# A change to a kernel

A Trainium2 kernel in raw Bass. Each change is traced through the code before it is run; then its result is given, and at the end why.

## The inputs

From the reference program:

~~~python
D_MODEL = 1024
BATCH = 1
SEQ = 256
DEPTH = 2
N_A_LAYERS = DEPTH // 2
N_B_LAYERS = DEPTH - N_A_LAYERS
CONV_WIDTH = 31
FOX_HEADS = 16
FOX_HEAD_DIM = D_MODEL // FOX_HEADS
MEM_LEN = 256
MEM_HEADS = 4
MEM_HEAD_DIM = D_MODEL // MEM_HEADS
D_FF = 4 * D_MODEL
Q_BLOCK = 128
RMS_EPS = 1e-6
LN_EPS = 1e-5
DEPTH_2 = 1
GLA_HEADS = 4
GLA_DK = D_MODEL // 16
GLA_DV = D_MODEL // 8
GLA_LOWRANK = 16
GLA_TAU = 16.0
GLA_CHUNK = 64
MOBA_HEADS = 4
MOBA_DH = 128
MOBA_BLOCK = 256
MOBA_TOPK = 3
MOBA_QCHUNK = 32
NUM_BUCKETS = 32
MAX_DISTANCE = 128
MAX_EXACT = NUM_BUCKETS // 2
D_FF_2 = 2816
FFN_RES = 0.5
EPS = 1e-6
N_MOD = 9
GLA_QK_W = GLA_HEADS * GLA_DK
GLA_V_W = GLA_HEADS * GLA_DV
MOBA_W = MOBA_HEADS * MOBA_DH
IN_SIZES = (GLA_QK_W, GLA_QK_W, GLA_V_W, GLA_LOWRANK, GLA_V_W, MOBA_W, MOBA_W, MOBA_W, D_MODEL, D_MODEL)
IN_WIDTH = sum(IN_SIZES)
_drawn_inputs = setup_inputs
def setup_inputs(seed=0):
    out = dict(first_inputs(seed))
    for name, value in second_inputs(seed + 1).items():
        if name != "x":
            out[name + "_2"] = value
    return out
def setup_inputs(seed=0):
    import zlib
    import numpy as np
    out = dict(_drawn_inputs(seed))
    spreads = {}
    factors = {'norm_mix_g': 2.958,
     'norm_mem_g': 8.0,
     'norm_memsrc_g': 8.0,
     'conv_pw1_b': 7.222,
     'conv_dw_b': 3.766,
     'conv_ln_g': 2.925,
     'conv_ln_b': 8.0,
     'kv_norm_g': 5.936,
     'b_ada_2': 6.522,
     'norm_ff1_2': 7.2,
     'norm_mix_2': 4.668,
     'b_gla_lr_2': 8.0,
     'gla_norm_2': 8.0,
     'rel_bias_2': 4.323,
     'norm_ff2_2': 7.532}
    for name, (base, spread) in spreads.items():
        noise = np.random.default_rng([zlib.crc32(name.encode()), seed]).standard_normal(out[name].shape)
        drawn = base * np.exp(spread * noise) if base else spread * noise
        out[name] = __import__('jax').numpy.asarray(drawn.astype(out[name].dtype))
    for name, factor in factors.items():
        out[name] = (out[name] * factor).astype(out[name].dtype)
    return out
~~~

## The kernel

This version passes the check below. Parts that the changes do not touch are left out, as marked.

~~~python
from contextlib import ExitStack
import numpy as np
import concourse.bass as bass
from concourse import mybir
F32 = mybir.dt.float32
F32R = mybir.dt.float32r
BF16 = mybir.dt.bfloat16
ACT = mybir.ActivationFunctionType
ALU = mybir.AluOpType
AX = mybir.AxisListType
P = 128
D = 1024
T = 256
KT = D // P
PAIRS = KT // 2
TT = T // P
# ... lines 17 to 20 left out
TAPS = 31
PAD = TAPS - 1
HEADS = 16
# ... lines 24 to 38 left out
DIRECT = ["pw2"]
# ... lines 40 to 51 left out
NCOL = _at
class Stage:
    def __init__(self, name, kind, chunks, elems, per_acc=1):
        self.name, self.kind, self.chunks, self.elems, self.per_acc = name, kind, chunks, elems, per_acc
        self.accs = chunks // per_acc
        self.native = name in NATIVE
def plan():
    full = KT * 256
    seq = [
# ... lines 61 to 66 left out
        Stage("foxk2", "cols", 1, full), Stage("foxq2", "cols", 1, full), Stage("foxv2", "rows", 1, full),
        Stage("foxk3", "cols", 1, full), Stage("foxq3", "cols", 1, full), Stage("foxv3", "rows", 1, full),
# ... lines 69 to 75 stand in the diff
    ring = acc = low = 0
    begun = {True: 0, False: 0}
    for s in seq:
        s.ring, s.base, s.acc_base, s.low_base = ring, begun[s.native], acc, low
# ... lines 80 to 89 left out
TILEWISE = [name for name in RESIDUALS if name not in OPEN]
LAST = PAIRS - 1
WHOLE = ["branch"]
FOX_BETWEEN = {0: [("q1", 0), ("q1", 1)], 1: [("v1", 0)], 2: [("v1", 1)], 3: [("k2", 0), ("k2", 1)],
               4: [("q2", 0), ("q2", 1)], 5: [("v2", 0)], 6: [("v2", 1)], 7: [("k3", 0), ("k3", 1)],
               8: [("q3", 0), ("q3", 1)], 9: [("v3", 0)], 10: [("v3", 1)]}
# ... lines 96 to 101 stand in the diff
assert all(s.ring % RING == s.base % RING for s in PLAN)
def ring_of(n):
    s = next(s for s in PLAN if not s.native and s.base <= n < s.base + s.chunks)
    return s.ring + n - s.base
NORMS = [("mix0", 0), ("mem", 0), ("memq0", 1), ("ff0", 1), ("fox", 2), ("memq1", 1),
         ("ff1", 1), ("ffa", 1), ("mixn", 1), ("ffb", 1), ("final2", 0)]
# ... lines 108 to 119 stand in the diff
def elems_of(n):
    return next(s.elems for s in PLAN if not s.native and s.base <= n < s.base + s.chunks)
# ... lines 122 to 127 left out
    return sum(STAGE[n].accs for n in names[:names.index(stage)])
def norm_index(name):
    return [n for n, _ in NORMS].index(name)
def norm_base(name):
    return PAIRS * sum(k for _, k in NORMS[:norm_index(name)])
def head_base(name):
    i = [a[0] for a in ATTENTIONS].index(name)
    return sum(a[1] for a in ATTENTIONS[:i]), sum(a[2] for a in ATTENTIONS[:i])
# ... lines 136 to 139 left out
def program(nc, dram, out):
    ctx = ExitStack()
    with ctx:
# ... lines 143 to 155 left out
        hA = place("hA", [P, KT, 2 * T], F32R)
        tsum = place("tsum", [P, 2, 2, T])
        aux = place("aux", [P, 2, 2, T])
# ... lines 159 to 161 left out
        cols = place("cols", [P, NCOL])
        mod = place("mod", [P, N_MOD * KT])
        cact = place("cact", [P, D])
        ones = place("ones", [P, P])
        ident = place("ident", [P, P])
# ... lines 167 to 169 left out
        small = place("small", [P, 4, TT * HEADS])
# ... lines 171 to 173 left out
        def phased(name, shape, kb, dt=F32):
            return place(name, shape, dt, at=region + int(kb * KB))
        hid = phased("hid", [P, KF, 2 * T], 0, F32R)
        hM = phased("hM", [P, KT, 2 * T], 0, F32R)
# ... lines 178 to 193 left out
        hB = phased("hB", [P, KT, 2 * T], 0, F32R)
# ... lines 195 to 207 left out
        inT = phased("inT", [P, 16, T], 0)
# ... lines 209 to 221 left out
        glrT = phased("glrT", [32, T], 62.5)
        o_gla = phased("o_gla", [P, G_HEADS, T], 48)
        toep = phased("toep", [P, G_HEADS, 3 * P], 42)
        mo = phased("mo", [P, 2, D], 16, F32R)
        prob2 = phased("prob2", [P, 2, TT, T], 54)
        probT2 = phased("probT2", [P, 2, TT, T], 58)
        assert region + 64 * KB <= nc.sbuf_usable_end, (region + 64 * KB, nc.sbuf_usable_end)
        def pb(name, shape):
# ... lines 230 to 232 left out
        turned = pb("turned", [P, TT, T])
        stat = pb("stat", [P, 2, T])
# ... lines 235 to 237 left out
        def S(name):
            if name not in sems:
                sems[name] = ctx.enter_context(nc.semaphore(name))
            return sems[name]
# ... lines 242 to 251 left out
        def groups(eng, n_chunks, body, unroll=RING, lead=0, tail=0, begun=0):
            first = lead
            last = max(first, (n_chunks - tail) // unroll * unroll)
            if last - first < 2 * unroll:
                first = last = begun
            for c in range(begun, first):
                body(c, c)
            if last > first:
                with eng.Fori(first // unroll, last // unroll) as i:
                    for k in range(unroll):
# ... lines 262 to 268 stand in the diff
        ROOT_AT = SUMS_AT + 1
        IN_TILE = [4, 6, 0, 2, 8, 10, 12, 14]
# ... lines 271 to 274 left out
        def _(sp):
            sp.dma_start(x[:], dram["xT"]).then_inc(S("x_loaded"), 16)
            sp.dma_start(cols[:], dram["cols"]).then_inc(S("cols_loaded"), 16)
            sp.dma_start(ones[:], dram["ones"]).then_inc(S("ones_loaded"), 16)
# ... lines 279 to 321 left out
        def _(pe):
# ... lines 323 to 380 left out
            def open_part(name, h, c, p, ready, after=None):
# ... lines 382 to 387 left out
                for kt in (2 * p, 2 * p + 1):
                    for sem, value in ready.get(kt, []):
                        pe.wait_ge(sem, value)
                    for j in range(2):
                        at = kt * 2 * P + j * P
# ... lines 393 to 399 left out
                if p == PAIRS - 1:
# ... lines 401 to 407 stand in the diff
                    slot = (st.base + known) % RING
                    kt_all = list(range(KT)) if half is None else list(range(half * PAIRS, (half + 1) * PAIRS))
                    begins, ends = half in (None, 0), half in (None, 1)
                    if pair is not None:
                        kt_all, begins, ends = [2 * pair, 2 * pair + 1], pair == 0, pair == PAIRS - 1
                    if st.per_acc == 1:
                        a, known_a, q = c, known, 0
                    else:
                        q = known % st.per_acc
                        a, known_a = None, known // st.per_acc
# ... lines 418 to 426 left out
                    if tilewise and st.kind == "cols":
# ... lines 428 to 470 left out
                def part(c, p):
# ... lines 472 to 478 left out
                    if p == PAIRS - 1:
                        mm.then_inc(S("chunk_done"), 1)
                        if after:
# ... lines 482 to 490 stand in the diff
                    for c in range(st.chunks):
                        body(c, c)
# ... lines 493 to 497 left out
            def pair_ready(base):
                ready = {2 * p: [(S("norm_lo"), base + p + 1)] for p in range(PAIRS)}
                for i, name in enumerate(TILED_OPERANDS):
                    if base == norm_base(name):
                        ready[KT - 2], ready[KT - 1] = [(S("tile_lo"), i + 1)], [(S("norm_lo"), base + PAIRS)]
                for i, name in enumerate(SINGLE):
                    if base == norm_base(name):
                        ready[0], ready[1] = [(S("first_lo"), i + 1)], [(S("norm_lo"), base + 1)]
# ... lines 506 to 516 stand in the diff
                    for j in range(2):
                        if tilewise and j == 0:
                            pe.wait_ge(S("tile_sq"), TILED_NORMS.index(name) + 1)
                        elif tilewise:
# ... lines 521 to 528 stand in the diff
                                                  start=False, stop=p == PAIRS - 1 and j == 1, skip_group_check=True)
                    mm.then_inc(S("norm_stat"), 1)
            def stat_read(q):
                pe.wait_ge(S("norm_var"), q)
            def keep_clock(n):
# ... lines 534 to 551 stand in the diff
                norm_sums(norm, [LAST], filler=10)
                if norm != "final2":
                    keep_clock(40)
            def attention(name, q, k, v, prob, probT, extra, dh, ready, leads=(), between={}, values_ready={}):
                _, n_heads, n_groups = next(a for a in ATTENTIONS if a[0] == name)
                b, gb = head_base(name)
                per_group = n_heads // n_groups
                causal = extra is not None
                def scores(h):
                    for sem, value in ready.get(h, []):
# ... lines 562 to 592 left out
                def values(h):
                    pe.wait_ge(S("att_turned"), b + h + 1)
                    for sem, value in values_ready.get(h, []):
                        pe.wait_ge(sem, value)
                    g = h // per_group
                    if h % per_group == 0 and gb + g >= 1:
                        pe.wait_ge(S("att_lo"), gb + g)
                    weights = probT[:, h % 2, :, :].rearrange("p a t -> p (a t)")
                    off = (h * dh) % P
                    rows = min(dh, P)
                    for dt in range(max(1, dh // P)):
                        for kt in range(TT):
                            first, at = queries(kt)
                            mm = nc.tensor.matmul(stat[off:off + rows, dt, first:T],
                                                  v(kt, h * dh + dt * P, rows), weights[:, at + first:at + T],
                                                  start=kt == 0, stop=kt == TT - 1, skip_group_check=True)
                    mm.then_inc(S("att_out"), 1)
# ... lines 610 to 616 left out
                for h in range(n_heads):
                    turn(h)
                    if h + 2 < n_heads:
                        scores(h + 2)
# ... lines 621 to 632 stand in the diff
                if c in (3, 4):
                    norm_sums("mem", [2 * c - 6, 2 * c - 5])
# ... lines 635 to 658 left out
            native("memk1", mem_h[1], {kt: (S("mem_h"), KT + kt + 1) for kt in range(KT)},
                   after=lambda c: ln_mean() if c == 2 else ln_squares([0, 1]) if c == 3 else None)
# ... lines 661 to 669 stand in the diff
            def fox_chunk(name):
                ready = pair_ready(nb) if name == "k0" else pair_ready(nb + PAIRS) if name == "q0" else None
                return linear(f"fox{name}", hB if name[0] == "q" else hA, ready, steps=True)[1]
            _, fox_gates = linear("foxf", hA, None, steps=True)
# ... lines 674 to 701 left out
                    open_part("foxo", fo_tile, c, p, fo_ready)
            def kept(name):
# ... lines 704 to 706 left out
            attention("fox", fq, fk, lambda kt, at, n: fv[:, kt, at:at + n], prob1, probT1, fox_bias, 64, scores_ready,
                      leads=[lambda: fox_chunk("k1")(0, 0, 0), None, lambda: fox_chunk("k1")(0, 0, 1)],
                      between={h: (lambda h=h: fox_between(h)) for h in range(HEADS)},
# ... lines 710 to 723 stand in the diff
                    pe.wait_ge(S("gla_exp"), i - 1)
# ... lines 725 to 760 left out
            def gla_sums():
                pe.wait_ge(S("gla_sq"), 1)
                pe.wait_ge(S("gla_exp"), NL + 1)
                for i in range(2):
# ... lines 765 to 785 stand in the diff
                else:
                    behind_mixing("incols")(c)
            def behind_mixing(stage):
                def after(c):
# ... lines 790 to 798 left out
                    elif stage == "ingates" and c == VALUES_AT:
                        gla_values()
# ... lines 801 to 807 stand in the diff
                gate_chunk(c, c)
# ... lines 809 to 813 left out
            attention("moba", inT[:, 8:12, :], inT[:, 12:16, :],
# ... lines 815 to 821 stand in the diff
                return hl.rearrange("p (s t) -> p s t", s=2)
            linear("branch", branch_tile, {0: [(S("gla_lo"), 1)], 4: [(S("att_lo"), gb + 1)], 5: [(S("att_lo"), gb + 2)],
                                  6: [(S("att_lo"), gb + 3)], 7: [(S("att_lo"), gb + 4)]})
            residual("out", hM, {c: [(S("branch_lo"), c + 1)] for c in range(KT)}, "ffb")
            linear("gu2", hA, pair_ready(norm_base("ffb")))
            residual("dn2", hid, {c: [(S("gu2_lo"), c + 1)] for c in range(KF2)}, "final2")
        @block.scalar
        def _(act):
            def wait(sem, value):
                act.wait_ge(S(sem), value)
            def direct_hi(st, c):
                act.wait_ge(direct_loaded[c], 16)
                nc.scalar.activation(wsplit[:, c, 0, :], direct[:, c, 1, :], ACT.Copy).then_inc(S("w_hi"), 1)
# ... lines 835 to 849 left out
            def linear(name, post=None, flush=None, width=T, steps=False, late=False, split=True):
                st = STAGE[name]
                def body(c, known):
                    if st.per_acc == 1:
                        if name not in RESIDUALS + WHOLE:
                            low(st, c, known, width)
                        if post:
                            post(c, known)
                    elif known % st.per_acc == 0 and post:
                        post(known // st.per_acc, known // st.per_acc)
                    if st.base + known + RING < N_CHUNKS and split and not (late and known == st.chunks - 1):
                        split_hi(st, c + RING, known + RING)
                if steps:
                    return body
                if st.per_acc == 1 and name != "pw1":
                    groups(act, st.chunks, body, lead=RING, tail=RING)
                else:
                    for c in range(st.chunks):
                        body(c, c)
                if flush:
                    flush()
            def norm_squares(name, src, ready, pairs=range(PAIRS)):
                q = norm_index(name)
# ... lines 873 to 881 stand in the diff
                for c in range(st.chunks):
                    n = st.base + c
                    wait("native_done", n + 1)
                    nc.scalar.activation(dest(c), acc[:, n % 2, :, 0:T], ACT.Copy).then_inc(S("memory_kept"), 1)
                    if after:
                        after(c)
            def inverse_root(sem, n, src, r, scale=1.0, bias=0.0):
                nc.scalar.activation(r, src, ACT.Ln, scale=scale, bias=bias).then_inc(S(sem), 1)
                wait(sem, n + 1)
# ... lines 891 to 897 stand in the diff
                else:
                    inverse_root("norm_root", 2 * q, stat[:, 0, :], root_of(name), 1 / D, col("rms_eps"))
            def norm_hi(name, dest, which=0, shift=None, pairs=range(PAIRS)):
                nb = norm_base(name) + PAIRS * which
                for p in pairs:
                    single = p == 0 and which == 0 and name in SINGLE
                    if shift is None and not single:
                        wait("norm_h", nb + p + 1)
                        nc.scalar.activation(dest[:, 2 * p:2 * p + 2, 0:T], tsum[:, p % 2, :, :],
                                             ACT.Copy).then_inc(S("norm_hi"), 1)
# ... lines 908 to 928 left out
            def residual(name, norm_name, dests, shift=None):
                st = STAGE[name]
                def ready(p):
                    return x_ready(name, p)
# ... lines 933 to 939 stand in the diff
                            if j == 0:
                                wait("tile_h", TILED_OPERANDS.index(norm_name) + 1)
                            else:
                                wait("norm_h", norm_base(norm_name) + PAIRS)
                            nc.scalar.activation(dests[0][:, kt, 0:T], tsum[:, LAST % 2, j, :],
                                                 ACT.Copy).then_inc(S("norm_hi" if j else "tile_hi"), 1)
                        if j == 0:
                            wait("x_tile", TILEWISE.index(name) + 1)
# ... lines 948 to 954 stand in the diff
                        last_tiles()
# ... lines 956 to 1010 left out
                tiles = 2 if name.startswith("mem") else 1
# ... lines 1012 to 1023 left out
                    nc.scalar.activation(dest(g * tiles, tiles), stat[:, 0:tiles, :], ACT.Copy).then_inc(S("att_hi"), 1)
# ... lines 1025 to 1046 left out
            def memory_attention(layer, prob, probT, dest):
                chunk = linear(f"memq{layer}", steps=True)
                attention(f"mem{layer}", 1 / 16, prob, probT, lambda at, n: dest[:, at:at + n, 0:T],
                          leads=[lambda: (chunk(0, 0), chunk(1, 1)), lambda: chunk(2, 2), lambda: chunk(3, 3)])
# ... lines 1051 to 1203 left out
            wait("chunk_done", s.base + s.chunks)
# ... lines 1205 to 1210 stand in the diff
                if i >= 1:
# ... lines 1212 to 1223 stand in the diff
                    behind_mixing("incols")(c, known)
            def behind_mixing(stage):
                def post(c, known):
# ... lines 1227 to 1248 left out
            gate_chunk = linear("ingates", post=behind_mixing("ingates"), steps=True)
            for c in range(ROOT_AT):
                gate_chunk(c, c)
            def gla_hi():
                wait("gla_o", 1)
                nc.scalar.activation(hA[:, 0:4, 0:T], o_gla[:], ACT.Copy).then_inc(S("gla_hi"), 1)
            attention("moba", float(P) ** -0.5, prob2, probT2,
# ... lines 1256 to 1262 stand in the diff
                nc.scalar.activation(gates[:, c, :, :], gates[:, c, :, :], ACT.Sigmoid).then_inc(S("gate_ready"), 1)
# ... lines 1264 to 1272 left out
        def _(dve):
            V = nc.vector
            def wait(sem, value):
                dve.wait_ge(S(sem), value)
# ... lines 1277 to 1293 left out
                    V.tensor_tensor(dst, t, spread(rstd[:], 2), ALU.mult).then_inc(S("acc_summed"), 1)
                    return
                V.tensor_tensor(dst, acc[:, par, :, 0:width], lowp[:, :, 0:width], ALU.add).then_inc(S("acc_summed"), 1)
# ... lines 1297 to 1343 left out
            def add_to_x(name, gain=None, bias=None, operand=None):
                st = STAGE[name]
                n = LAST * TILEWISE.index(name) if name not in OPEN else 0
                def add(a, ka, part, scalars, op):
# ... lines 1348 to 1352 left out
                    for j in range(2):
                        kt = 2 * a + j
                        last = V.scalar_tensor_tensor(out=x[:, kt, :], in0=halves[:, j, :], scalar=scalars(kt),
# ... lines 1356 to 1371 left out
                    done.then_inc(S("acc_summed" if j else "x_tile"), 1)
# ... lines 1373 to 1387 left out
                def combine(a, ka):
# ... lines 1389 to 1397 left out
                    if name in OPEN:
                        add(a, ka, 0, first, ALU.add if bias else ALU.mult).then_inc(S("acc_summed"), 1)
                    else:
                        add(a, ka, 0, first, ALU.add if bias else ALU.mult).then_inc(S("x_half"), 1)
                        wait("x_half", n + a + 1)
                        add(a, ka, 1, gain, ALU.mult).then_inc(S("acc_summed"), 1)
# ... lines 1404 to 1412 stand in the diff
                       before=before,
# ... lines 1414 to 1434 left out
            def norm_apply(name, src, dest, gain, which=0, shift=None, pairs=range(PAIRS)):
# ... lines 1436 to 1444 left out
                def lo(p):
# ... lines 1446 to 1452 left out
                    if shift is None:
                        last = V.tensor_tensor(dest[:, 2 * p:2 * p + 2, T:2 * T], tsum[:, p % 2, :, :],
# ... lines 1455 to 1459 left out
                for p in pairs:
                    if which or p >= 2:
                        wait("norm_lo", nb + p - 1)
                    for j in range(2):
                        kt = 2 * p + j
                        last = V.scalar_tensor_tensor(out=tsum[:, p % 2, j, :], in0=src[:, kt, :], scalar=gain(kt),
# ... lines 1466 to 1540 left out
                tiles = 2 if name.startswith("mem") else 1
# ... lines 1542 to 1557 left out
                                    dest(0, g * tiles, tiles).bitcast(F32), ALU.subtract).then_inc(S("att_lo"), 1)
# ... lines 1559 to 1577 left out
            def memory_attention(layer, queries, prob, dest):
                chunk = plain(f"memq{layer}", queries, steps=True)
                attention(f"mem{layer}", 1 / 16, prob, in_hl(dest, 0),
                          leads=[lambda: (chunk(0, 0), chunk(1, 1)), lambda: chunk(2, 2), lambda: chunk(3, 3)])
# ... lines 1582 to 1745 left out
            def final1_pair(p):
                for kt in (2 * p, 2 * p + 1):
                    last = V.scalar_tensor_tensor(out=x[:, kt, :], in0=x[:, kt, :], scalar=col("final1", kt),
# ... lines 1749 to 1753 left out
            modulation_parts([(4, "mixn")])
# ... lines 1755 to 1774 stand in the diff
                else:
                    behind_mixing("incols")(c, known)
# ... lines 1777 to 1799 left out
            def gla_variance(c, known):
                if c == ROOT_AT:
                    wait("gla_stat", 1)
                    wait("gla_masked", 2 * NL + 2)
# ... lines 1804 to 1811 stand in the diff
                                post=behind_mixing("ingates"), steps=True)
# ... lines 1813 to 1816 left out
            def gla_newton():
                wait("gla_var", 2)
                wait("gla_root", 2)
                newton("gla_rstd", 0, flat, auxf, inT[:, 0:4, :].rearrange("p a t -> p (a t)"))
            def gla_gate():
                wait("gla_kept", 1)
                V.tensor_tensor(of, of, auxf, ALU.mult).then_inc(S("gla_norm"), 1)
                wait("gla_norm", 1)
                V.scalar_tensor_tensor(out=of, in0=of, scalar=col("gla"), in1=inT[:, 4:8, :].rearrange("p a t -> p (a t)"),
                                       op0=ALU.mult, op1=ALU.mult).then_inc(S("gla_o"), 1)
            def gla_lo():
                wait("gla_hi", 1)
                V.tensor_tensor(hA[:, 0:4, T:2 * T], o_gla[:], hA[:, 0:4, 0:T].bitcast(F32), ALU.subtract).then_inc(S("gla_lo"), 1)
            def moba_out(part, at, n):
                hl = mo[:, at:at + 1, :] if at < 2 else hA[:, 4 + at:5 + at, :]
# ... lines 1832 to 1839 stand in the diff
                par = (st.acc_base + c) % 2
# ... lines 1841 to 1845 left out
                V.tensor_tensor(t, acc[:, par, :, 0:T], gates[:, c, :, :], ALU.mult).then_inc(S("acc_summed"), 1)
                wait("acc_summed", st.acc_base + c + 1)
                V.tensor_tensor(t[:, 0, :], t[:, 0, :], t[:, 1, :], ALU.add).then_inc(S("branch_r"), 1)
# ... lines 1849 to 1867 left out
                    last = V.tensor_scalar(x[:, kt, :], x[:, kt, :], col("final2", kt), None, ALU.mult)
# ... lines 1869 to 1871 left out
            for p in range(PAIRS):
                pair = x[:, 2 * p:2 * p + 2, :]
                V.tensor_tensor(pair, pair, spread(rstd[:], 2), ALU.mult).then_inc(S("final_ready"), 1)
        @block.gpsimd
        def _(pool):
# ... lines 1877 to 1883 stand in the diff
                    wait("gla_scores", i)
                G.tensor_tensor(qe[:], inT[:, 0:2, :], decay[:], ALU.mult).then_inc(S("gla_qk"), 1)
                G.tensor_tensor(ke[:], inT[:, 2:4, :], decay[:], ALU.mult).then_inc(S("gla_qk"), 1)
# ... lines 1887 to 1893 left out
    before = (i[:, None] <= i[None, :]).astype(np.float32)
# ... lines 1895 to 1921 left out
def by_columns(w, width=256):
    n = w.shape[1] // width
    return tiles(w, [slice(None)] * n, [slice(c * width, (c + 1) * width) for c in range(n)])
def paired(w, step, n):
    return tiles(w, [slice(None)] * n, [np.r_[c * P:(c + 1) * P, (step + c) * P:(step + c + 1) * P] for c in range(n)])
def layout(a):
# ... lines 1928 to 1953 left out
    for layer in range(2):
# ... lines 1955 to 1965 left out
        for g, chunk in enumerate(by_columns(w)):
# ... lines 1967 to 1971 left out
                              [slice(m * P, (m + 1) * P) for c in range(4) for m in (2 * c, 2 * c, 2 * c + 1, 2 * c + 1)])
# ... lines 1973 to 1979 stand in the diff
    out["branch"] = by_columns(np.concatenate([a["w_br_gla_2"][0], a["w_br_moba_2"][0]]), P)
# ... lines 1981 to 1998 left out
~~~

## The check

Each version is built for the chip and then run in the instruction-level simulator with its race detector on. The run must end, and the outputs must be finite and agree with the reference within bounds. A version can fail by a data race, a semaphore race, a deadlock, NaN or inf, wrong values, a read of memory that it has not written, or a refusal by the build. The simulator fills memory that was never written with NaN and refuses most reads of bytes that still belong to an earlier tile.

## Change 1, to the kernel above

~~~diff
--- before.py
+++ after.py
@@ -69,7 +69,8 @@
         Stage("foxo", "cols", 4, full), Stage("memq1", "cols", 4, full), Stage("memo1", "cols", 4, full),
         Stage("up1", "cols", 16, full), Stage("down1", "deep32", 16, full, 4),
         Stage("gu1", "cols", KF2, full), Stage("dn1", "deep22", 16, 11 * P, 4),
-        Stage("inlr", "rows16", 1, KT * 16), Stage("incols", "cols", 8, full), Stage("inrows", "rows", 4, full),
+        Stage("incol0", "cols", 1, full), Stage("inlr", "rows16", 1, KT * 16), Stage("incols", "cols", 7, full),
+        Stage("inrows", "rows", 4, full),
         Stage("ingates", "cols", 8, full), Stage("branch", "branch", 8, KT * P), Stage("out", "cols", 4, full),
         Stage("gu2", "cols", KF2, full), Stage("dn2", "deep22", 16, 11 * P, 4),
     ]
@@ -96,6 +97,7 @@
 FOX_DONE = {h: name for h, parts in FOX_BETWEEN.items() for name, half in parts if half == 1}
 FOX_OPEN = {11: [(0, 0), (1, 0)], 12: [(2, 0), (0, 1)], 13: [(1, 1)], 14: [(0, 2)]}
 FOX_LAST = [(1, 2), (2, 1), (0, 3), (1, 3), (2, 2), (2, 3), (3, 0), (3, 1), (3, 2), (3, 3)]
+MEMORY_OPEN = {2: (0, 0), 3: (1, 0)}
 PLAN = plan()
 STAGE = {s.name: s for s in PLAN}
 N_CHUNKS = PLAN[-1].base + PLAN[-1].chunks
@@ -108,12 +110,21 @@
 DEFERRED = {"memq0": "memq0", "up0": "ff0", "memq1": "memq1", "up1": "ff1"}
 TILED_NORMS = ["memq0", "ff0", "fox", "ff1", "ffa", "mixn", "ffb", "final2"]
 TILED_OPERANDS = ["memq0", "ff0", "ff1"]
+FOLLOWS = {"pw2": "memq0", "memo0": "ff0", "down0": "fox", "foxo": "memq1", "memo1": "ff1", "down1": "ffa",
+           "dn1": "mixn", "out": "ffb", "dn2": "final2"}
+FOLDED = ["fox", "mixn", "ffb", "final2"]
+def square_at(name, p):
+    return 0 if name in FOLDED and p == LAST else p % 2
+def fold_count(name, n):
+    return 2 * FOLDED.index(name) + n
+def stat_count(q):
+    return sum(2 if n in FOLDED else PAIRS for n, _ in NORMS[:q])
 LN_TABLE = 3
 SINGLE = ["fox", "ffa", "mixn", "ffb"]
 ATTENTIONS = [("mem0", MEM_HEADS, MEM_HEADS), ("fox", HEADS, HEADS // 2), ("mem1", MEM_HEADS, MEM_HEADS),
               ("moba", G_HEADS, G_HEADS)]
 ADA_STAGES = [("down0", range(15)), ("foxv1", range(1)), ("foxv2", range(1)), ("down1", range(15)),
-              ("gu1", range(19)), ("dn1", range(7)), ("incols", range(4)), ("ingates", (1, 2)), ("gu2", range(8))]
+              ("gu1", range(19)), ("dn1", range(7)), ("incols", range(3)), ("ingates", (1, 2, 3)), ("gu2", range(8))]
 ADA_SLOTS = [(name, c) for name, chunks in ADA_STAGES for c in chunks]
 ADA_TILE = {slot: m for m, slot in enumerate(ADA_SLOTS)}
 assert len(ADA_SLOTS) == N_MOD * KT
@@ -262,7 +273,7 @@
                         body(i * unroll + k, first + k)
             for c in range(last, n_chunks):
                 body(c, c)
-        LEVEL_SLOTS = [("incols", c) for c in range(4, 8)] + [("inrows", c) for c in range(4)] + [("ingates", 0)]
+        LEVEL_SLOTS = [("incols", c) for c in range(3, 7)] + [("inrows", c) for c in range(4)] + [("ingates", 0)]
         assert len(LEVEL_SLOTS) == NL + 2
         LEVEL_OF = {slot: lv for lv, slot in enumerate(LEVEL_SLOTS)}
         VALUES_AT, SUMS_AT = 1, 2
@@ -401,7 +412,7 @@
                     mm.then_inc(S("chunk_done"), 1)
                     if after:
                         after(c)
-            def linear(name, h, ready, after=None, steps=False):
+            def linear(name, h, ready, after=None, steps=False, parts=False, begun=()):
                 st = STAGE[name]
                 h = h if callable(h) else tile_of(h)
                 def body(c, known, half=None, pair=None):
@@ -482,9 +493,13 @@
                             after(c)
                 def begin():
                     for c, p in ((0, 0), (1, 0), (0, 1), (1, 1), (0, 2), (0, 3), (1, 2), (1, 3)):
+                        if (c, p) in begun:
+                            continue
                         part(c, p)
                         if (c, p) == (1, 0) and name in DEFERRED:
                             norm_sums(DEFERRED[name], [PAIRS - 2, PAIRS - 1])
+                if parts:
+                    return part
                 if steps:
                     return begin, body
                 if st.per_acc > 1:
@@ -506,11 +521,17 @@
                 return ready
             def norm_sums(name, pairs=range(PAIRS), filler=0):
                 q = norm_index(name)
+                first = LAST - 1 if name in FOLDED else 0
                 for p in pairs:
+                    if p < first:
+                        continue
                     tilewise = p == LAST and name in TILED_NORMS
-                    if not tilewise:
+                    at = 1 if name in FOLDED and p == first else square_at(name, p)
+                    if name in FOLDED and p == first:
+                        pe.wait_ge(S("squares_folded"), fold_count(name, 2))
+                    elif not tilewise:
                         pe.wait_ge(S("norm_sq"), PAIRS * q + p + 1)
-                    if p == 0 and q > 0:
+                    if p == first and q > 0:
                         stat_read(q)
                     if name == "ffa" and p == 0:
                         pe.wait_ge(S("gain_sq"), 2)
@@ -521,8 +542,8 @@
                             if filler:
                                 keep_clock(filler)
                             pe.wait_ge(S("norm_sq"), PAIRS * q + p + 1)
-                        mm = nc.tensor.matmul(stat[:, 0, :], ones[:], aux[:, p % 2, j, :],
-                                              start=p == 0 and j == 0, stop=p == PAIRS - 1 and j == 1,
+                        mm = nc.tensor.matmul(stat[:, 0, :], ones[:], aux[:, at, j, :],
+                                              start=p == first and j == 0, stop=p == PAIRS - 1 and j == 1,
                                               skip_group_check=True)
                         if name == "ffa":
                             mm = nc.tensor.matmul(stat[:, 1, :], gain_sq[:, 2 * p + j, :], aux[:, p % 2, j, :],
@@ -534,18 +555,22 @@
                 pe.wait_ge(S("ident_bf"), 1)
                 for _ in range(n):
                     nc.tensor.matmul(turned[:, 0, :], ident_bf[:], mask_bf[:], start=True, stop=True)
-            def residual(name, h, ready, norm, parts=()):
+            def residual(name, h, ready, norm, parts=(), begun=()):
                 per = STAGE[name].per_acc
                 lag = 2 if per == 1 else 1
                 early = []
                 def after(c):
-                    if (c + 1 - lag) % per == 0 and c + 1 > lag:
+                    if norm in FOLDED and per > 1:
+                        if c == LAST * per + 1:
+                            early.extend(range(LAST))
+                            norm_sums(norm, early)
+                    elif (c + 1 - lag) % per == 0 and c + 1 > lag:
                         early.append((c + 1 - lag) // per - 1)
                         norm_sums(norm, early[-1:])
                 for c, p in parts:
                     open_part(name, h, c, p, ready, after)
                 if not parts:
-                    linear(name, h, ready, after=after)
+                    linear(name, h, ready, after=after, begun=begun)
                 if norm in DEFERRED.values():
                     return
                 norm_sums(norm, range(len(early), PAIRS - 1))
@@ -621,12 +646,17 @@
                     if h in between:
                         between[h]()
                     values(h)
-            def memory_attention(layer, hl, q, k, v, prob, probT, kept):
+            def memory_tiles(layer):
+                gb = head_base(f"mem{layer}")[1]
+                return {2 * p: [(S("att_lo"), gb + p + 1)] for p in range(PAIRS)}
+            def memory_attention(layer, hl, q, k, v, prob, probT, kept, dest):
                 st = STAGE[f"memq{layer}"]
+                out_part = linear(f"memo{layer}", dest, memory_tiles(layer), parts=True)
                 begin, chunk = linear(st.name, hl, pair_ready(norm_base(st.name)), steps=True)
                 attention(f"mem{layer}", q, k, v, prob, probT, None, 256,
                           {h: [kept, (S("acc_summed"), st.acc_base + h + 1)] for h in range(MEM_HEADS)},
-                          leads=[begin, lambda: chunk(2, 2), lambda: chunk(3, 3)])
+                          leads=[begin, lambda: chunk(2, 2), lambda: chunk(3, 3)],
+                          between={h: (lambda c=c, p=p: out_part(c, p)) for h, (c, p) in MEMORY_OPEN.items()})
             pe.wait_ge(S("ones_loaded"), 16)
             norm_sums("mix0")
             def behind_pw1(c):
@@ -661,9 +691,8 @@
             native("memv1", mem_h[1], after=lambda c: ln_squares([2, 3]) if c == 0 else None)
             residual("pw2", hM, {2 * p: [(S("ln_lo"), p + 1)] for p in range(PAIRS)}, "memq0")
             memory_attention(0, hA, mq0, mk0, lambda kt, at, n: mv0[:, kt, at:at + n], prob0, probT0,
-                             (S("memory_kept"), 2 * KT))
-            gb = head_base("mem0")[1]
-            residual("memo0", hM, {2 * p: [(S("att_lo"), gb + p + 1)] for p in range(PAIRS)}, "ff0")
+                             (S("memory_kept"), 2 * KT), hM)
+            residual("memo0", hM, memory_tiles(0), "ff0", begun=MEMORY_OPEN.values())
             linear("up0", hA, pair_ready(norm_base("ff0")))
             residual("down0", hid, {2 * c: [(S("up0_lo"), c + 1)] for c in range(KF // 2)}, "fox")
             nb = norm_base("fox")
@@ -710,14 +739,17 @@
                       values_ready={4 * g: [kept(f"v{g}")] for g in range(1, 4)})
             residual("foxo", fo_tile, fo_ready, "memq1", parts=FOX_LAST)
             memory_attention(1, hA, mq1, mk1, lambda kt, at, n: mv1[:, at // T, kt, at % T:at % T + n], prob1, probT1,
-                             (S("memory_back"), 32))
-            gb = head_base("mem1")[1]
-            residual("memo1", hB, {2 * p: [(S("att_lo"), gb + p + 1)] for p in range(PAIRS)}, "ff1")
+                             (S("memory_back"), 32), hB)
+            residual("memo1", hB, memory_tiles(1), "ff1", begun=MEMORY_OPEN.values())
             linear("up1", hA, pair_ready(norm_base("ff1")))
             residual("down1", hid, {2 * c: [(S("up1_lo"), c + 1)] for c in range(KF // 2)}, "ffa")
             linear("gu1", hA, pair_ready(norm_base("ffa")))
             residual("dn1", hid, {c: [(S("gu1_lo"), c + 1)] for c in range(KF2)}, "mixn")
-            linear("inlr", hA, pair_ready(norm_base("mixn")))
+            _, in_col = linear("incol0", hA, pair_ready(norm_base("mixn")), steps=True)
+            _, in_lr = linear("inlr", hA, None, steps=True)
+            for p in range(PAIRS):
+                in_col(0, 0, pair=p)
+                in_lr(0, 0, pair=p)
             def level_spans(lv):
                 i = lv if lv < NL else NL
                 if i >= 2:
@@ -765,21 +797,21 @@
                     mm = nc.tensor.matmul(span_banks[i][:].rearrange("p a t -> p (a t)"), ones[:],
                                           aux[:, i, :, :].rearrange("p a t -> p (a t)"), start=True, stop=True)
                 mm.then_inc(S("gla_stat"), 1)
+            def turn_lr():
+                pe.wait_ge(S("acc_summed"), STAGE["inlr"].acc_base + 1)
+                for tt in range(TT):
+                    mm = nc.tensor.transpose(turned[0:16, 0, tt * P:(tt + 1) * P],
+                                             small[:, 0, tt * 16:(tt + 1) * 16], ident[:])
+                mm.then_inc(S("lr_turn"), 1)
             def behind_incols(c):
                 if c == 0:
-                    pe.wait_ge(S("acc_summed"), STAGE["inlr"].acc_base + 1)
-                    for tt in range(TT):
-                        mm = nc.tensor.transpose(turned[0:16, 0, tt * P:(tt + 1) * P],
-                                                 small[:, 0, tt * 16:(tt + 1) * 16], ident[:])
-                    mm.then_inc(S("lr_turn"), 1)
-                elif c == 1:
                     pe.wait_ge(S("lr_turned"), 2)
                     pe.wait_ge(S("wlr_loaded"), 16)
                     for tt in range(TT):
                         mm = nc.tensor.matmul(turned[:, tt, :], glrT[0:17, tt * P:(tt + 1) * P], wlr[:],
                                               start=True, stop=True)
                     mm.then_inc(S("lr_logits"), 1)
-                elif c == 3:
+                elif c == 2:
                     pe.wait_ge(S("loga_ready"), 1)
                     pe.wait_ge(S("spans_loaded"), 32)
                     level_spans(0)
@@ -801,7 +833,12 @@
                     elif stage == "ingates" and c == SUMS_AT:
                         gla_sums()
                 return after
-            linear("incols", hA, None, after=behind_incols)
+            _, in_chunk = linear("incols", hA, None, after=behind_incols, steps=True)
+            in_chunk(0, 0, 0)
+            turn_lr()
+            in_chunk(0, 0, 1)
+            for c in range(1, STAGE["incols"].chunks):
+                in_chunk(c, c)
             linear("inrows", hA, None, after=behind_mixing("inrows"))
             _, gate_chunk = linear("ingates", hA, None, after=behind_mixing("ingates"), steps=True)
             for c in range(ROOT_AT):
@@ -815,7 +852,8 @@
                       lambda kt, at, n: inV[:, kt, 512 + at:512 + at + n], prob2, probT2, moba_bias, P,
                       {0: [(S("gla_kept"), 1), (S("toep_loaded"), 16)], 1: [(S("gla_var"), 2)]},
                       leads=[None, lambda: gate_chunk(3, 3), lambda: gate_chunk(4, 4)],
-                      between={h: (lambda c=h + 5: gate_chunk(c, c)) for h in range(3)})
+                      between={0: lambda: gate_chunk(5, 5), 1: lambda: gate_chunk(6, 6),
+                               2: lambda: gate_chunk(7, 7, 0), 3: lambda: gate_chunk(7, 7, 1)})
             gb = head_base("moba")[1]
             def branch_tile(kt):
                 hl = mo[:, kt - 4, 0:2 * T] if kt in (4, 5) else hA[:, kt, :]
@@ -873,9 +911,11 @@
                 for p in pairs:
                     for sem, value in ready(p):
                         wait(sem, value)
-                    if p >= 2:
-                        wait("norm_stat", PAIRS * q + p - 1)
-                    nc.scalar.activation(aux[:, p % 2, :, :], src[:, 2 * p:2 * p + 2, :],
+                    if p >= 2 and name in FOLDED:
+                        wait("squares_folded", fold_count(name, p - 1))
+                    elif p >= 2:
+                        wait("norm_stat", stat_count(q) + p - 1)
+                    nc.scalar.activation(aux[:, square_at(name, p), :, :], src[:, 2 * p:2 * p + 2, :],
                                          ACT.Square).then_inc(S("norm_sq"), 1)
             def memory_out(name, dest, after=None):
                 st = STAGE[name]
@@ -891,7 +931,7 @@
                 nc.scalar.activation(r, r, ACT.Exp, scale=-0.5).then_inc(S(sem), 1)
             def norm_root(name):
                 q = norm_index(name)
-                wait("norm_stat", PAIRS * (q + 1))
+                wait("norm_stat", stat_count(q + 1))
                 wait("log_table", q + (1 if q < LN_TABLE - 1 else 2))
                 if name == "ffa":
                     inverse_root("norm_root", 2 * q, stat[:, 1, :], rstd[:], 1 / D, col("eps_sq"))
@@ -933,7 +973,6 @@
                 deferred = norm_name in DEFERRED.values()
                 def last_tiles():
                     q = norm_index(norm_name)
-                    wait("norm_stat", PAIRS * q + LAST - 1)
                     for j in range(2):
                         kt = 2 * LAST + j
                         if deferred:
@@ -948,7 +987,11 @@
                         else:
                             for sem, value in ready(LAST):
                                 wait(sem, value)
-                        nc.scalar.activation(aux[:, LAST % 2, j, :], x[:, kt, :],
+                        if j == 0 and norm_name in FOLDED:
+                            wait("squares_folded", fold_count(norm_name, 2))
+                        elif j == 0:
+                            wait("norm_stat", stat_count(q) + LAST - 1)
+                        nc.scalar.activation(aux[:, square_at(norm_name, LAST), j, :], x[:, kt, :],
                                              ACT.Square).then_inc(S("norm_sq" if j else "tile_sq"), 1)
                 def pair_done(p):
                     if p == LAST and name in TILEWISE:
@@ -1205,6 +1248,7 @@
             act.dma_start(spans[:], dram["spans"]).then_inc(S("spans_loaded"), 16)
             act.dma_start(lmask[:], dram["lmask"]).then_inc(S("spans_loaded"), 16)
             act.dma_start(wlr[:], dram["wlr"]).then_inc(S("wlr_loaded"), 16)
+            linear("incol0")
             linear("inlr", width=16)
             def level_decay(i):
                 wait("gla_span", i + 1)
@@ -1212,12 +1256,12 @@
                     wait("gla_qk", 2 * i)
                 nc.scalar.activation(decay[:], span_banks[i % 2][:], ACT.Exp).then_inc(S("gla_exp"), 1)
             def behind_incols(c, known):
-                if c == 2:
+                if c == 1:
                     log_sigmoid(loga[:], za[:], zl[:], "lr_z", 1)
-                    wait("acc_summed", STAGE["incols"].acc_base + 2)
+                    wait("acc_summed", STAGE["incols"].acc_base + 1)
                     nc.scalar.activation(aux[:], inT[:, 4:8, :].rearrange("p (a b) t -> p a b t", a=2),
                                          ACT.Sigmoid).then_inc(S("og_sig"), 1)
-                elif c == 3:
+                elif c == 2:
                     wait("loga_ready", 1)
                     level_decay(0)
                 else:
@@ -1256,7 +1300,7 @@
                       lambda at, n: mo[:, at:at + 1, 0:T] if at < 2 else hA[:, 4 + at:5 + at, 0:T],
                       leads=[None, lambda: gate_chunk(3, 3), lambda: gate_chunk(4, 4)],
                       between={0: lambda: gate_chunk(5, 5), 1: lambda: gate_chunk(6, 6),
-                               2: lambda: gate_chunk(7, 7), 3: gla_hi})
+                               3: lambda: (gla_hi(), gate_chunk(7, 7))})
             hi = hidden_hi("branch", hM)
             def branch(c, known):
                 wait("acc_summed", STAGE["ingates"].acc_base + c + 1)
@@ -1404,9 +1448,17 @@
                     if operand:
                         wait("acc_summed", st.acc_base + a + 1)
                         operand_h(operand[0], a, x, operand[2])
+                norm_name = FOLLOWS[name]
                 def before(c, known):
                     if operand and known >= 1:
                         operand_lo(operand[0], c - 1, operand[1])
+                    if norm_name in FOLDED and known in (2 * st.per_acc, 3 * st.per_acc):
+                        p = known // st.per_acc - 1
+                        wait("norm_sq", PAIRS * norm_index(norm_name) + p + 1)
+                        if p == 2:
+                            wait("squares_folded", fold_count(norm_name, 1))
+                        V.tensor_tensor(aux[:, 1, :, :], aux[:, 1, :, :], aux[:, 0, :, :],
+                                        ALU.add).then_inc(S("squares_folded"), 1)
                     if st.per_acc > 1 and known == st.chunks - 2:
                         last_tile(LAST, LAST, 0, bias or gain)
                 linear(name, combine=combine,
@@ -1755,20 +1807,22 @@
             wait("mod_used", 4)
             norm("mixn", x, [(hA, modulated(4))], shift=3 * SEGMENT)
             V.memset(glrT[:], 1.0).then_inc(S("lr_turned"), 1)
+            linear("incol0", dest=lambda a: inT[:, IN_TILE[0]:IN_TILE[0] + 2, :])
             linear("inlr", dest=lambda a: small[:, 0, :].rearrange("p (r n) -> p r n", r=TT), width=16)
-            def behind_incols(c, known):
+            def turned_lr(c, known):
                 if c == 0:
                     wait("lr_turn", 1)
                     wait("lr_turned", 1)
                     V.tensor_copy(glrT[0:16, :], turned[0:16, 0, :]).then_inc(S("lr_turned"), 1)
-                elif c == 1:
+            def behind_incols(c, known):
+                if c == 0:
                     wait("lr_logits", 1)
                     V.tensor_copy(loga[:], turned[:]).then_inc(S("lr_z"), 1)
-                elif c == 2:
+                elif c == 1:
                     wait("lr_z_ln", 3)
                     V.scalar_tensor_tensor(out=loga[:], in0=loga[:], scalar=0.0, in1=za[:],
                                            op0=ALU.min, op1=ALU.subtract).then_inc(S("loga_ready"), 1)
-                elif c == 3:
+                elif c == 2:
                     wait("og_sig", 1)
                     og = inT[:, 4:8, :].rearrange("p (a b) t -> p a b t", a=2)
                     V.tensor_tensor(og, og, aux[:], ALU.mult).then_inc(S("og_silu"), 1)
@@ -1804,8 +1858,8 @@
                     for i in range(2):
                         V.tensor_scalar(tsum[:, i, :, :], span_banks[i][:], 1.0 / P, RMS_EPS, ALU.mult,
                                         ALU.add).then_inc(S("gla_var"), 1)
-            linear("incols", dest=lambda a: inT[:, IN_TILE[a]:IN_TILE[a] + 2, :], post=behind_incols,
-                   straight=True)
+            linear("incols", dest=lambda a: inT[:, IN_TILE[a + 1]:IN_TILE[a + 1] + 2, :], before=turned_lr,
+                   post=behind_incols, straight=True)
             linear("inrows", dest=lambda a: inV[:].rearrange("p r (c n) -> p r c n", n=T)[:, :, a, :],
                    post=behind_mixing("inrows"), straight=True)
             gate_chunk = linear("ingates", dest=lambda a: gates[:, a, :, :], before=gla_variance,
@@ -1832,8 +1886,8 @@
                 return hl[:, :, part * T:(part + 1) * T]
             attention("moba", float(P) ** -0.5, prob2, moba_out,
                       leads=[None, lambda: gate_chunk(3, 3), lambda: gate_chunk(4, 4)],
-                      between={0: lambda: (gate_chunk(5, 5), gla_newton()), 1: lambda: (gate_chunk(6, 6), gla_gate()),
-                               2: lambda: gate_chunk(7, 7), 3: gla_lo})
+                      between={0: lambda: (gate_chunk(5, 5), gla_newton()), 1: lambda: gate_chunk(6, 6),
+                               2: gla_gate, 3: lambda: (gla_lo(), gate_chunk(7, 7))})
             lo = lo_of("branch", hM, False)
             st = STAGE["branch"]
             for c in range(KT):
@@ -1877,7 +1931,7 @@
             G = nc.gpsimd
             def wait(sem, value):
                 pool.wait_ge(S(sem), value)
-            wait("acc_summed", STAGE["incols"].acc_base + 4)
+            wait("acc_summed", STAGE["incols"].acc_base + 3)
             for i in range(NL + 1):
                 wait("gla_exp", i + 1)
                 if i:
@@ -1973,7 +2027,8 @@
     w = a["w_in_2"][0]
     sizes = [256, 256, 512, 16, 512, 512, 512, 512, D, D]
     gq, gk, gv, glr, gog, mq, mk, mv, ga, gb = np.split(w, np.cumsum(sizes)[:-1], axis=1)
-    out["incols"] = by_columns(np.concatenate([gog, gq, gk, mq, mk], axis=1))
+    mixing = by_columns(np.concatenate([gog, gq, gk, mq, mk], axis=1))
+    out["incol0"], out["incols"] = mixing[:1], mixing[1:]
     out["inrows"] = by_columns(np.concatenate([gv, mv], axis=1))
     out["inlr"] = by_columns(glr, 16)
     out["ingates"] = paired(np.concatenate([ga, gb], axis=1), KT, KT)
~~~

### Trace

1. Hunks in order.
 - Plan: `incol0` (1 chunk) precedes `inlr`; `incols` shrinks to 7.
 - Tables: `MEMORY_OPEN`, `FOLLOWS`, `FOLDED`, `square_at`, `fold_count`, `stat_count`; ADA_STAGES and LEVEL_SLOTS shift by one.
 - PE: `linear` gains `parts`, `begun`; `norm_sums` skips pairs for folded norms; `residual` delays sums; memory attention opens two parts of `memo`; `incol0`/`inlr` interleave by pair; `turn_lr` moves; gate chunk 7 is halved.
 - ACT: square slots and waits, `norm_root`, `last_tiles`, `incol0`, shifted `behind_incols`, `gla_hi` before gate 7.
 - DVE: folding adds on `aux`, `incol0`, `turned_lr`, moved `gla_gate`/`gla_lo`.
 - Pool: first wait becomes `acc_base + 3`. Host: weights split.

2. Counts. ADA slots before: 15+1+1+15+19+7+4+2+8 = 72. After: 15+1+1+15+19+7+3+3+8 = 72 = N_MOD*KT. LEVEL_SLOTS before and after: 4+4+1 = 9, so the length assert holds. Total native-free chunks stay 1+1+7 = 1+8, so the later bases are unchanged. The ring assert `s.ring % RING == s.base % RING` is about chunk positions; moving one chunk from one native-free stage to another shifts `inlr` and the start of `incols` by one and leaves the stages after them alone. ADA slots in `ingates` are now (1,2,3); chunk 3 is a lead of moba. Does the ada code handle that slot on each engine? The consumers are left out; the last slot of the mod order shifts only from incols chunk 3 (old) to ingates 3. Old global chunks of incols 0-3 correspond to new incol0, incols 0-2; thus one slot moved to ingates 3. The modulation part it feeds would be needed by ffb or final2, later than ingates 3.

3. Host data. `mixing = by_columns(... [gog, gq, gk, mq, mk])` has 512+256+256+512+512 = 2048 columns, 8 chunks. `tiles` likely returns an array or list; `mixing[:1]` and `mixing[1:]` slice both alike. IN_TILE[0] = 4 goes to `incol0`, IN_TILE[a+1] to `incols`. Chunks: incol0→inT 4:6, incols 0→6:8, 1→0:2, 2→2:4, 3→8:10 onwards. gog fills 4:8, gq 0:2, gk 2:4. Pool needs gk and gq: `acc_base + 3` counts incols 0,1,2, that is gq and gk. Closed by that arithmetic.

4. Folding semaphores. For a folded norm such as mixn behind dn1 (chunks 16, per_acc 4): ACT squares pair 0 into aux 0, pair 1 into aux 1, pair 2 into `square_at` = 0, pair 3 into 0. Pair 2 waits `squares_folded >= fold_count(name, 1)`, the first add of aux1 += aux0. Pair 3 waits `fold_count(name, 2)`, after the second add. DVE `before` at known 8 has p = 1: waits norm_sq >= PAIRS*q+2, adds. At known 12, p = 2: waits norm_sq +3 and the first fold, adds. PE at first = 2: waits fold 2, reads aux slot 1; at p = 3 reads slot 0. The matmul for p = 2 starts, p = 3 stops. The sum is right: aux1 = s0+s1+s2, aux0 = s3.

5. Is `out` per_acc 1? `out` has "cols", 4 chunks: known in (2,3). p = 1 at known 2, p = 2 at known 3. norm_sq for pair 1 needs ACT's square of pair 1, which needs x pair 1 from DVE combine of chunk 1. Is combine of chunk 1 before `before(2)` on DVE? `before(c, known)` runs ahead of chunk 2's combine, after combine of chunk 1. ACT squares pair 1 after its x is ready, and in `pair_done`. The question is whether ACT's square of pair p lags: ACT's residual body may square pair p one chunk later, after work that itself needs DVE. For `out`, ACT at chunk 2 does `split_hi(c+RING)` needing PE's chunk done or dma, not DVE's chunk 2. For names in RESIDUALS, `if name not in RESIDUALS + WHOLE: low(...)` is skipped, so ACT does not feed DVE's chunk 2 with lowp. The post order is in left-out lines, but the visible `post(c, known)` precedes `split_hi`.

6. PE in `residual` for `out`: per = 1, so the `elif` branch runs: lag 2; c=2 gives c+1-2 = 1, early [0], norm_sums(norm, [0]) skipped by `p < first`; c = 3 gives early [1], skipped. Then `norm_sums(norm, range(2, 3))` does p = 2, then `norm_sums(norm, [LAST])`. For per 4: c == 13 does early 0..2, sums p = 2 after chunk 13. That waits for fold 2, made at DVE known 12 before chunk 12. Is DVE's `before(12)` run for each chunk or each acc? `known == st.chunks - 2` is compared in the same function, so it counts chunks. At chunk 12 DVE needs pair 2's squares, from acc 2 (chunk 11). PE has chunk 12 and 13 issued before waiting; no cycle unless DVE's earlier work needs later PE, and it does not.

7. A symbolic loop: does `known` take 8 and 12 in DVE's `linear`? `groups` passes `body(i * unroll + k, first + k)`, where `known` aliases a loop representative. For 16 chunks with RING unroll, `last - first < 2*unroll` decides whether the stage is unrolled. `known == st.chunks - 2` in passing code would be reached only in tail or unrolled code. On ACT, per_acc > 1 goes to `for c in range(st.chunks)`. On PE `if st.per_acc > 1` also branches to a plain loop. DVE's choice is left out; the per_acc handling on the two sister engines and `operand_lo(operand[0], c - 1, ...)` suggest straight code, but this remains unseen.

8. aux write hazards. ACT's pair 0 for mixn writes aux 0, pair 1 aux 1; earlier readers must have finished. Previous norm ffa's aux matmuls: ACT's `norm_root(ffa)` waited `stat_count(q+1)`, covering them. stat_count over NORMS: non-folded contribute 4, folded 2; PE increments norm_stat once per executed p, thus 2 for folded. `last_tiles` waits stat_count(q)+2 for non-folded: the matmul of pair 1 (third wait value p-1 = 2). Correct.

9. Other norm_stat waiters: ones on DVE or elsewhere with `PAIRS * ...` would be too high after fox. `newton` waits probably on norm_root; the visible ACT waits all changed. Unseen lines might contain `norm_stat`, for instance around the gain_sq or DVE newton; nothing printed shows one. aux reuse in GLA: ACT's Sigmoid writes aux after mixn's root, fine. DVE's fold for ffb: aux also read by `gla_sums` matmuls, and `gla_stat` is waited by DVE, with ACT ordered through later chains.

10. Does the fold's in-place add on DVE race with PE's slot-0 use? ACT's rewriting of slot 0 waits the fold's increment, and PE reads slot 1 after fold 2. For pair 0 of the norm: slot 0 and 1 free. DVE's own add two waits fold 1. Closed by `wait("squares_folded", fold_count(norm_name, 1))`. The ACT write of pair 1 to slot 1 is covered by norm_sq >= +2; the engine is FIFO, so pair 0 too.

11. Last tile of the folded norm, tilewise: PE waits `tile_sq` for j = 0, then norm_sq +4. ACT squares tile j of pair 3 into slot 0 after fold 2. `if not tilewise` became `elif not tilewise`; the folded p = 2 is not LAST, so it takes the first branch. `p == first and q > 0` does stat_read(q): the norm_var wait protects the `stat` bank from the earlier norm. For mix0, q = 0 none. But norm_sums in dn1 was earlier at c=1.. and now later, which is safe.

12. `final2` follows dn2 and fox follows down0; both per_acc 4. FOLLOWS covers every `add_to_x` name printed; a missing key would be a KeyError. foxo is in; dn1, out, dn2, memo, down, pw2 are in: nine residual stages against norms minus mix0 and mem = nine. `foxo`: memq1 not folded.

13. Memory opening. `MEMORY_OPEN = {2: (0,0), 3: (1,0)}`; `between[h]()` precedes `values(h)`. Part (0,0) waits `att_lo >= gb+1`, the first head's output split. n_groups = 4, so heads = groups. At h = 2, values(0) and values(1) are issued; att_lo gb+1 depends on head 0's att_out only. Part (1,0) uses the same kt. Accumulator banks: memo chunks 0 and 1 use acc parity slots; before h = 2 leads have issued memq chunks 0..3 and DVE drained them at `acc_base + h + 1`: scores(2), scores(3) waited for acc_summed of chunks 2 and 3. scores(h+2) for h = 0 and 1 precede h = 2. So acc is free, and the part itself holds its own left-out wait. Weight splits: memo chunk 0,1 are needed at PE while attention runs; ACT's `split_hi` for them happens in memq's bodies at `split_hi(c + RING)`, or earlier, depending on RING. With leads 0..3 on ACT done before attention heads or in the order of leads, chunk c+RING covers at least memo 0 and 1 if RING is up to 4; chunk 3 lead precedes. If RING were 2, memo0,1 are split by memq 2,3. Good either way.

14. Does the part write `chunk_done` early? `if p == PAIRS - 1` only. The open accumulation in acc across attention matmuls: other groups write stat/turned/score banks, not acc. `hM` as dest: memory head outputs go to hM for layer 0 and hB for layer 1; the same tensors the residual read. `begun` skips (0,0) and (1,0) in begin; but `(c, p) == (1, 0) and name in DEFERRED` is passed over by continue only for memo, not DEFERRED. `native` and `after` are unaffected.

15. `incol0`/`inlr` interleave: `in_col(0, 0, pair=p)`, `in_lr(0, 0, pair=p)`. pair sets kt_all to two tiles, `begins = pair == 0`. `inlr` is rows16 kind; its pair path must work; before, `linear("inlr", hA, pair_ready)` ran with one chunk. Both accumulators stay open: acc parity of consecutive acc bases differ, hence separate banks. `ready` None for inlr, hA tile ready waits run in in_col of the same pair first. Does body with pair honour `ready`, given foxq0 uses pair_ready with steps? The `pair` parameter existed before; its earlier users are among fox chunks. ACT: `linear("incol0")` then `linear("inlr")` low/split order. Deadlock question: PE waits acc free for inlr before incol0 finishes; needs acc_summed of two stages back, dn2-like dn1's last, already done by norm. ACT low for incol0 waits chunk_done of incol0, issued at pair 3 before inlr's. No cycle.

16. `turn_lr` and `incols` halves: `in_chunk(0,0,0)`; then PE waits acc_summed of inlr; DVE processes inlr after incol0. `in_chunk(0,0,1)` ends with after(0), waiting lr_turned 2. DVE's `turned_lr` at `before` c == 0, on chunk 0, waits lr_turn, copies, increments; post c = 0 waits lr_logits. PE posts logits in after(0) after chunk 0. DVE needs chunk 0's acc, given. No cycle. `small` read precedes. ACT: incols chunk 1 post `log_sigmoid` waits lr_z 1, made in DVE post 0. ACT's low for chunk 1 comes before post, so DVE chunk 1 has its operand; DVE post 1 waits lr_z_ln 3 from ACT's post 1. ACT Sigmoid reads inT 4:8 after `acc_base+1`: incol0 and incols 0. Its aux write is unordered by norm? The mixn root waits cover it. ACT post 2 waits loga_ready; DVE post 2 waits og_sig. Consistent. ACT else-branch c = 0 calls `behind_mixing("incols")(0)`, keyed by LEVEL_OF and absent; earlier c = 0,1 did likewise.

17. LEVEL timing: PE level_spans(0) at c = 2, next levels at 3..6. Level i ≥ 1 on PE and ACT keep their relation, shifted by one. Pool's wait for `acc_base+3` is reached after DVE chunk 2; ACT level_decay(1) waits gla_qk 2. `else` branches keep chains.

18. Moba moves: DVE between 1 is gate 6, between 2 gla_gate, between 3 gla_lo then gate 7. ACT between 3: gla_hi (waits gla_o 1 from DVE between 2), then gate 7. DVE gla_lo waits gla_hi. PE: gate 7 half 0 at h = 2, half 1 at h = 3, before values(3). ACT at h=3 then low for gate 7 waits chunk_done, issued by PE before values(3). If ACT's and DVE's between(3) precede their output of head 2 or softmax of head 3, PE's values(3) follows half 1; PE's half 1 follows values(2) and its turn(3), which needs softmax 3 from ACT/DVE. Whether ACT runs between(3) after head 3's softmax is left out, but PE's printed order is turn(3), between, so the matched order requires it; the former gate chunks at h = 0..2 used the same slot with low on ACT after PE's chunk in between(h).
 gla_gate reads inT 4:8 (og), and gla_newton uses inT 0:4 as scratch; neither is a moba operand, which are 8:16. hA 0:4 is written by gla_hi, while gate 7 half 0 and half 1 on PE read hA as its moving operand at all kt! Gate chunk 7 reads hA tiles: half 0 covers kt 0..3, half 1 kt 4..7. gla_hi overwrites hA[:, 0:4, 0:T] and needs half 0 finished. Before, ACT's gate 7 (waiting chunk_done) preceded gla_hi; now gla_hi comes ahead of it.

19. What orders gla_hi after half 0? PE issues half 0 at h = 2 before values(2); values(2) increments att_out on its last matmul. If ACT waits att_out for head 2 before gla_hi at between(3), matmuls complete in program order, so half 0 is finished. moba heads=groups; the output copy `att_hi` for g waits att_out; ACT's order of output(2) against between(3) is in left-out lines. Also the DVE mo/hA 6,7 writes for heads 2 and 3: `at >= 2` writes hA[:, 4+at], that is tiles 6 and 7. Head 2's output goes to hA tile 6 while half 1 (kt 4..7) is issued on PE at h = 3, after values(2)!

20. Follow it: old code issued gate 7 at h = 2 before values(2), so att_out of head 2 implied gate 7 done, and hA 6 was free. Now PE order is half 0, values(2), [scores none], turn(3), half 1, values(3). ACT writes `hA[:, 6, 0:T]` for head 2 on att_out b+3. Half 1 reads hA kt 6 high part. What would order that write behind half 1? Only if ACT performs output of head 2 after its between(3), whose gate 7 low waits chunk_done. PE values(3) waits `att_lo >= gb+g` = gb+3 before writing stat, since `h % per_group == 0 and gb + g >= 1`; so head 2's output must be done before values(3) but may follow half 1. If ACT's order is between(h) then output of h-1, gate 7's low wait closes it; DVE's gla_lo, gate 7 likewise precede. That is the deciding left-out order. Under this order gla_hi precedes output(2), so att_out(2) does not order it against half 0; but turn(3) on PE comes after half 0 and its att_turn is waited on by the engine that copies probT. Under the other order, half 1 could read hA 6 overwritten.

21. Which is it? The author moved gla_hi from standing after gate 7 and put gate 7 after gla_hi at slot 3, with the halves exactly fitting kt 0..3 against GLA's tiles 0:4: deliberate about tiles 0..3. `part` of fox similarly has FOX_BETWEEN at h 0..10, giving no evidence. The old head-1/2 relation: with old slot 3 holding gla_hi and gate 7 at 2, both orders worked. Tile 6 remains exposed.

22. Weighing. The folding, counts, and incol0 move close on printed lines. The riskiest access is ACT's write of hA tile 6 by moba head 2 against gate 7's second half reading kt 4..7, ordered only if ACT outputs head 2 after its slot 3; the printed lines leave that open. ACT emitting head h-1's output late, just ahead of values' need, is the natural software pipeline, since PE does turn(h) and between(h) before values(h), and the `between` work would fill that gap. If the order is the other, a data race is met first. The forecast leans to a pass, with the race as the main alternative.

Verdict before the run: it passes the check (chance of passing: 60 in 100).

### Result

The version failed with a data race.

~~~text
RaceCondition: Single-core race (core 0)
WRITE(hA_54) without proper synchronization with prior op READ(hA_54) which is PE instruction #6292, but this WRITE is only synchronized with PE instructions through #6277.
Prior Instruction I-7730 :  PE Matmult out=[dt.float32@acc_set+1536:[[2048, 128], [1, 256]]] in=[dt.float32r@hA_54_set+3072:[[4096, 128], [1, 256]], dt.float32r@wsplit_51_set+16000:[[16384, 128], [1, 128]]] start_tensor_calc=False stop_tensor_calc=False tile_size=(128, 128) tile_position=(0, 0) 
Current Instruction I-11002 : ACT Activation wait:S[att_out]>=27 out=[dt.float32r@hA_54_set+3072:[[4096, 128], [1, 256]]] in=[dt.float32@stat_set:[[512, 128], [1, 256]], 0, 1, 0] func=ActivationFunctionType.Copy  update:S[att_hi]++1
~~~

## Trying a fix

Step 20 found this fault. hA offset 3072 is tile 6, and `att_out` 27 (24 earlier heads plus three) is moba head 2's copy. It covers PE only through #6277, whereas the read #6292 belongs to gate chunk 7's second half. The whole chunk must precede `values(2)`.

~~~diff
--- before.py
+++ after.py
@@ -854,5 +854,5 @@
                       leads=[None, lambda: gate_chunk(3, 3), lambda: gate_chunk(4, 4)],
                       between={0: lambda: gate_chunk(5, 5), 1: lambda: gate_chunk(6, 6),
-                               2: lambda: gate_chunk(7, 7, 0), 3: lambda: gate_chunk(7, 7, 1)})
+                               2: lambda: gate_chunk(7, 7)})
             gb = head_base("moba")[1]
             def branch_tile(kt):
~~~

Gate chunk 7 now reads all of hA before `values(2)`, so `att_out` 27 covers those reads for head 2's copy. The message shows that ACT copies head 2 before its gate 7 work, so the later `gla_hi` on tiles 0 to 3 is likely covered too. ACT and DVE keep the new order, and no count moves. The remaining risk is a hidden fault in the folded squares of `ffb` or `final2`; this weighs modestly, since `fox` and `mixn` were already traversed. Chance of passing: 84 in 100.

The patched version passed the check.

The run confirms that issuing all of gate chunk 7 before `values(2)` removes the race; the patched version was not run on a chip. This cures the fault. It gives up the chunk's split, so PE issues no gate matmuls in slot 3. "The whole chunk must precede" is too strong: of the second half, only the matmuls that read tile 6 must. Another destination for head 2 than `hA[:, 4 + at:5 + at, 0:T]` would also serve.

## Why change 1 failed

The rule comes from code and message: a wait covers PE only up to the incrementing matmul. The passing kernel ran all of chunk 7 at h = 2, where `between[h]()` precedes `values(h)`, and matmuls complete in program order (TensorE page), so head 2's wait covered it. A chip could be harmed: engines run independently (architecture page), and the gate could take attention output as its operand. Not run.

The trace in hindsight. Steps 18 to 20 reached the pair, down to tile 6, head 2 and `att_out`; step 21 rightly left tile 6 exposed, and step 22 went wrong by leaning to a pass. Step 22 leaned, unchecked, on ACT's order: that "emitting head h-1's output late" would put it behind chunk 7's `chunk_done` wait. The message refutes that. The ACT lines that place the copy are left out, so its order is read from the message.

The printed code pointed the same way. `if at < 2` sends heads 0 and 1 to `mo` and only later heads to `hA`. With gates at h = 0, 1, 2 that split makes sense if output h-1 is not protected by slot h; head 1 would otherwise not have needed `mo`. Step 21 rightly saw that the halves fit the `gla_hi` tiles, but looked for evidence of ACT's order in the fox slots and passed over this split. Step 2 was also wrong on a side point that plays no part in the reported race: six ADA tiles, 58 to 63, move to later slots, the last of them from `ingates` 2 to `ingates` 3, not one tile from `incols` 3. Step 11 also dated the old early sums of `dn1` wrongly: with a lag of 1 and four chunks per accumulator they ran at c = 4, 8 and 12, not from c = 1. That too has no part in the race.

Step 19's other doubt, `gla_hi` over tiles 0 to 3, likely closes: ACT's wait for 27 stands ahead of it and covers half 0. The patched version keeps that write in `hA`, and passed with all of chunk 7 ahead of `values(2)`.

To carry over. When part of a matmul chunk is moved behind the matmul whose semaphore releases a buffer, list each tile the moved part still reads and check every writer released by that count. Where the only guard of an exposed tile is the order of work on another engine, look for lines that fix that order; while it is only assumed, count the tile as a likely fault.
